# A change to a kernel

A Trainium2 kernel in Tile. Each change is traced through the code before it is run; then its result is given, and at the end why.

## The inputs

From the reference program:

~~~python
D_MODEL = 1024
BATCH = 1
SEQ = 256
DEPTH = 2
N_MIXERS = 2
N_HEADS = 16
HEAD_DIM = D_MODEL // N_HEADS
MOBA_BLOCK = 256
MOBA_TOPK = 3
Q_CHUNK = 32
ROPE_THETA = 10000.0
CONV_WIDTH = 3
D_FF = 2816
RMS_EPS = 1e-6
NEG_INF = -1e30
N_CONV_LAYERS = (DEPTH + 1) // 2
N_ATTN_LAYERS = DEPTH // 2
DEPTH_2 = 1
HEAD_DIM_2 = 64
Q_BLOCK = 128
EPS = 1e-6
NEG = -1e30
FORCE_SCORE = 1e4
SB_HEADS = 8
SB_W = SB_HEADS * HEAD_DIM_2
NSA_HEADS = 8
NSA_GROUPS = 2
NSA_HPG = NSA_HEADS // NSA_GROUPS
NSA_W = NSA_HEADS * HEAD_DIM_2
NSA_KV_W = NSA_GROUPS * HEAD_DIM_2
CMP_LEN = 32
CMP_STRIDE = 16
SEL_BLOCK = 64
SEL_TOPN = 4
WINDOW = 256
HGRN_HEADS = 4
HGRN_DK = 128
HGRN_DV = 128
HGRN_K_W = HGRN_HEADS * HGRN_DK
HGRN_V_W = HGRN_HEADS * HGRN_DV
HGRN_CHUNK = 64
N_BRANCH = 3
IN_SPLITS = (SB_W, SB_W, SB_W, NSA_W, 6 * NSA_KV_W, 3 * NSA_HEADS, HGRN_K_W, HGRN_K_W, HGRN_V_W, HGRN_V_W, N_BRANCH * D_MODEL)
IN_WIDTH = sum(IN_SPLITS)
PEER_HEADS = 8
PEER_NKEYS = 128
PEER_TOPK = 16
def setup_inputs(seed=0):
    out = dict(first_inputs(seed))
    for name, value in second_inputs(seed + 1).items():
        if name != "x":
            out[name + "_2"] = value
    return out
def setup_inputs(seed=0):
    import zlib
    import numpy as np
    out = dict(_drawn_inputs(seed))
    spreads = {}
    factors = {'ffn_norm': 3.174,
     'norm_mix_2': 6.92,
     'norm_ffn_2': 64.0,
     'nsa_cmp_pe_2': 31.928,
     'hgrn_norm_2': 24.224,
     'norm_final_2': 8.1}
    for name, (base, spread) in spreads.items():
        noise = np.random.default_rng([zlib.crc32(name.encode()), seed]).standard_normal(out[name].shape)
        drawn = base * np.exp(spread * noise) if base else spread * noise
        out[name] = jnp.asarray(drawn.astype(out[name].dtype))
    for name, factor in factors.items():
        out[name] = (out[name] * factor).astype(out[name].dtype)
    return out
~~~

## The kernel

This version passes the check below. Parts that the changes do not touch are left out, as marked.

~~~python
from collections import deque
from contextlib import ExitStack
import numpy as np
import concourse.bass as bass
import concourse.tile as tile
from concourse import mybir
from concourse._compat import with_exitstack
F32 = mybir.dt.float32
F32R = mybir.dt.float32r
BF16 = mybir.dt.bfloat16
F16 = mybir.dt.float16
I32 = mybir.dt.int32
# ... lines 13 to 17 left out
P = 128
# ... lines 19 to 30 left out
def _weights(inp):
# ... lines 32 to 53 left out
    half = np.arange(32)
    qk = [np.concatenate([64 * (4 * a + h) + 32 * x + half for h in range(4)]) for a in range(4) for x in range(2)]
# ... lines 56 to 107 left out
def _constants():
# ... lines 109 to 127 left out
    msk = []
    for m in (64, 32, 16, 8, 4, 2, 1):
# ... lines 130 to 133 left out
        msk.append((r // (2 * m) == c // (2 * m)) & (r % (2 * m) < m) & (c % (2 * m) >= m))
    msk.append(r == c)
    put("hg_lev", np.concatenate(lev, axis=1))
    put("hg_msk", np.concatenate(msk, axis=1))
# ... lines 138 to 143 left out
    for tt in range(2):
# ... lines 145 to 215 left out
class K:
# ... lines 217 to 268 left out
    def mm3(self, out, wh, wl, xh, xl, start, stop):
        mm = self.nc.tensor.matmul
        mm(out, wh, xh, start=start, stop=False, skip_group_check=True)
        mm(out, wh, xl, start=False, stop=False, skip_group_check=True)
        mm(out, wl, xh, start=False, stop=stop, skip_group_check=True)
# ... lines 274 to 321 left out
    def tok_rows(self, acc, ws, banks, xh, xl, w):
        mm = self.nc.tensor.matmul
        for k, (hi, lo) in ws:
            for tt, ch in banks:
                ts, c = slice(tt * P, (tt + 1) * P), slice(ch * 512, ch * 512 + w)
                o = acc[tt][ch][:, :w]
                mm(o, xh(k)[:, ts], hi[:, c], start=k == 0, stop=False, skip_group_check=True)
                mm(o, xl(k)[:, ts], hi[:, c], start=False, stop=False, skip_group_check=True)
                mm(o, xh(k)[:, ts], lo[:, c], start=False, stop=k == NK - 1, skip_group_check=True)
# ... lines 331 to 355 left out
    def rstd(self, sq=None, pool=None, width=D, cols=T, tag="rstd"):
        nc = self.nc
        mm = nc.tensor.matmul
# ... lines 359 to 363 left out
        for t in range(n):
            for m, s in enumerate(sq):
                mm(b[:, t:t + 1], s[:, t * P:(t + 1) * P], self.ones[:, 0:1], start=t == 0 and m == 0, stop=m == len(sq) - 1, skip_group_check=True)
# ... lines 367 to 385 left out
    def spread(self, out, r):
        nc = self.nc
        n = r.shape[1]
        for h in range(0, n, 4):
            b = self.bank()
            c = min(4, n - h)
            for t in range(h, h + c):
                d = self.small.tile([P, P], F32, name="rs_d")
                nc.vector.tensor_scalar(d, self.ident, r[:, t:t + 1], None, ALU.mult)
                nc.tensor.matmul(b[:, (t - h) * P:(t - h + 1) * P], self.ones, d, start=t == h, stop=True, skip_group_check=True)
# ... lines 396 to 524 left out
    def moba(self, need):
# ... lines 526 to 528 left out
        with ExitStack() as c:
# ... lines 530 to 566 left out
            def scores(u):
                bs = [self.bank() for _ in range(2)]
                for o, qs, ke in ((slice(0, 128), slice(0, 128), 128), (slice(128, 384), slice(128, 256), 256)):
                    for i in range(2):
                        rs = slice(64 * i, 64 * i + 64)
                        nc.tensor.matmul(bs[i][:, o], q[rs, u, qs], k[rs, u, 0:ke], start=qs.start == 0, stop=True,
                                         skip_group_check=True, tile_position=(64 * i, 0))
# ... lines 574 to 579 left out
            def pv(u):
                b = self.bank()
                for h0 in (4 * u, 4 * u + 2):
                    o = 256 * (h0 // 2 % 2)
                    for kt in range(2):
                        for i in range(2):
                            h = h0 + i
                            oo = b[64 * i:64 * i + 64, o + 128 * kt:o + 256]
                            nc.tensor.matmul(oo, v[:, kt, 64 * h:64 * h + 64], pt[:, h, 0:256] if kt == 0 else pt[:, h, 256:384],
                                             start=kt == 0 and h % 4 < 2, stop=kt == 1, skip_group_check=True, tile_position=(0, 64 * i))
# ... lines 590 to 646 left out
    def hybrid(self, acc):
        nc, tc = self.nc, self.tc
        xh, xl = (lambda k: self.xh[:, k]), (lambda k: self.xl[:, k])
        with ExitStack() as c:
# ... lines 651 to 661 left out
            def stats():
                self.need(("x", NK - 1, self.serial))
                b = self.bank()
                for i, ss in enumerate((self.ss, ss2)):
                    for t in range(2):
                        nc.tensor.matmul(b[:, 2 * i + t:2 * i + t + 1], ss[:, t * P:(t + 1) * P], self.ones[:, 0:1],
                                         start=i + t == 0, stop=True, skip_group_check=True)
# ... lines 669 to 725 left out
            for k in range(NK):
# ... lines 727 to 730 left out
                for tt in range(2):
                    ts = slice(tt * P, (tt + 1) * P)
                    o, cs = ta[tt][:, :280], slice(512, 792)
                    nc.tensor.matmul(o, xh(k)[:, ts], hi[:, cs], start=k == 0, stop=False, skip_group_check=True)
                    nc.tensor.matmul(o, xl(k)[:, ts], hi[:, cs], start=False, stop=False, skip_group_check=True)
                    nc.tensor.matmul(o, xh(k)[:, ts], lo[:, cs], start=False, stop=k == NK - 1, skip_group_check=True)
# ... lines 737 to 797 left out
    def stick_breaking(self, q, k, v, ov, done):
        nc, tc = self.nc, self.tc
        with ExitStack() as c:
# ... lines 801 to 806 left out
            mm = nc.tensor.matmul
            def part0(u):
                zs = [self.bank() for _ in range(2)]
                for o, ks, qs in ((slice(0, 256), slice(0, 128), slice(0, 256)), (slice(256, 384), slice(128, 256), slice(128, 256))):
                    for i in range(2):
                        rs = slice(64 * i, 64 * i + 64)
                        mm(zs[i][:, o], k[rs, u, ks], q[rs, u, qs], start=o.start == 0, stop=False, skip_group_check=True,
# ... lines 814 to 827 left out
            def part2(z, hi, lo):
                for n, s in enumerate((hi, lo)):
                    mm(z[:, 0:384], tri, s, start=False, stop=n == 1, skip_group_check=True)
                    mm(z[:, 128:256], one, s[:, 2], start=False, stop=n == 1, skip_group_check=True)
# ... lines 832 to 835 left out
            def part3(u, aa):
                if u % 2 == 0:
                    self.sb_o = self.bank()
                for kt in range(2):
                    for i in range(2):
                        h = 2 * u + i
                        o = self.sb_o[64 * i:64 * i + 64, u % 2 * T + 128 * kt:(u % 2 + 1) * T]
                        mm(o, v[:, kt, 64 * h:64 * h + 64], aa[i][:, 0:256] if kt == 0 else aa[i][:, 256:384],
                           start=kt == 0 and u % 2 == 0, stop=kt == 1, skip_group_check=True, tile_position=(0, 64 * i))
# ... lines 845 to 862 left out
    def nsa(self, c, q, k, xc, v, gate, ov):
        nc, tc = self.nc, self.tc
        mm = nc.tensor.matmul
        if True:
# ... lines 867 to 886 left out
            for i in range(2):
# ... lines 888 to 892 left out
                for l in range(16):
                    for g in range(2):
                        gs = slice(64 * g, 64 * g + 64)
                        mm(b[gs, 0:15], wc[:, l], xpe[i][:, g, l], start=l == 0, stop=l == 15, skip_group_check=True, tile_position=(0, 64 * g))
# ... lines 897 to 912 left out
            for tt in range(2):
                for i in range(4):
                    mm(b5[:, tt, i], q[:, i, tt * P:(tt + 1) * P], kc, start=tt + i == 0, stop=True, skip_group_check=True)
# ... lines 916 to 940 left out
            def scores(i, br):
                bs = [self.bank() for _ in range(2)]
                for o, qs, ke in ((slice(0, 128), slice(0, 128), 128), (slice(128, 384), slice(128, 256), 256)):
                    for g in range(2):
                        gs = slice(64 * g, 64 * g + 64)
                        mm(bs[g][:, o], q[gs, i, qs], k[gs, br, 0:ke], start=qs.start == 0, stop=True, skip_group_check=True,
# ... lines 947 to 957 left out
            def pv(i, br, pts):
# ... lines 959 to 961 left out
                for kt in range(2):
                    for g in range(2):
                        vs = slice(128 * br + 64 * g, 128 * br + 64 * g + 64)
                        mm(oo[g][:, 128 * kt:], v[:, kt, vs], pts[g][:, 0:256] if kt == 0 else pts[g][:, 256:384],
                           start=kt == 0 and br == 0 and i % 2 == 0, stop=False, skip_group_check=True, tile_position=(0, 64 * g))
                if br == 1:
                    cs = slice(32 * i, 32 * i + 32)
                    for g in range(2):
                        mm(oo[g], vc[cs, 64 * g:64 * g + 64], pcT[cs, g], start=False, stop=True, skip_group_check=True,
                           tile_position=(32 * i, 64 * g))
                    if i % 2 == 1:
                        nc.vector.tensor_copy(ov[:, i - 1:i + 1], self.ns_o.rearrange("p (a t) -> p a t", a=2))
            s1, s2, al = {}, {}, {h: load_bias(h) for h in (0, 4)}
            for n in range(len(units) + 2):
                if n >= 2:
                    pv(*units[n - 2], s2.pop(n - 2))
                if 0 <= n - 1 < len(units):
                    s2[n - 1] = []
                    for pr in s1.pop(n - 1):
                        s2[n - 1].append(transposes(pr))
                        yield 0.3
                if n < len(units):
                    i, br = units[n]
                    s1[n] = []
                    for g, b in enumerate(scores(i, br)):
                        s1[n].append(soften(4 * g + i, br, b))
                        if br == 1 and i < 3:
                            al[4 * g + i + 1] = load_bias(4 * g + i + 1)
                        yield 0.4
    def hgrn_gates(self, p, hf, hq, hk):
        nc = self.nc
        lb = p.tile([P, 4], F32, name="lb")
        olb = p.tile([P, 4], F32, name="olb")
        nc.vector.tensor_tensor(lb, self.vec("hlb"), self.vec("hlb"), ALU.subtract)
        nc.scalar.activation(lb, lb, AF.Exp)
        nc.vector.reciprocal(olb, lb)
        nc.vector.tensor_tensor(lb, lb, olb, ALU.mult)
        nc.vector.tensor_tensor(lb, lb, lb, ALU.subtract)
        nc.vector.tensor_scalar(olb, lb, -1.0, 1.0, ALU.mult, ALU.add)
        sg = self.sqp.tile([P, 4, T], F32, name="hsg", tag="sq")
        nc.scalar.activation(sg, hq, AF.Sigmoid)
        nc.scalar.activation(hf, hf, AF.Sigmoid)
        nc.vector.tensor_tensor(hq, hq, sg, ALU.mult)
        for h in range(4):
            nc.vector.tensor_scalar(hf[:, h], hf[:, h], olb[:, h:h + 1], lb[:, h:h + 1], ALU.mult, ALU.add)
        nc.vector.tensor_scalar(hk, hf, -1.0, 1.0, ALU.mult, ALU.add)
        nc.vector.tensor_scalar(hf, hf, TINY, None, ALU.max)
        nc.scalar.activation(hf, hf, AF.Ln)
    def hgrn(self, c, q, k, lf, iv, gg, ov):
        nc, tc = self.nc, self.tc
        mm = nc.tensor.matmul
        if True:
            p = c.enter_context(tc.tile_pool(name="hg", bufs=1, reuse_waits="tile"))
            lev = self.con_load(p, "hg_lev", F32R)
            msk = self.con_load(p, "hg_msk").bitcast(I32)
            lfh = p.tile([P, 2, 4, P], F32R, name="lfh")
            lfl = p.tile([P, 2, 4, P], F32R, name="lfl")
            for tt in range(2):
                b = self.bank()
                for h in range(4):
                    nc.tensor.transpose(b[:, h * P:(h + 1) * P], lf[:, h, tt * P:(tt + 1) * P], self.ident)
                self.split(lfh[:, tt], lfl[:, tt], b.rearrange("p (h k) -> p h k", h=4))
            yield 1.2
            osq = self.sqp.tile([P, 4 * T], F32, name="osq", tag="sq")
            x = p.tile([P, 8, 2, P], F32, name="hx")
            at = p.tile([P, 3, P], F32, name="hat")
            def front(h):
                for tt in range(2):
                    for l4 in range(2):
                        b = self.bank()
                        for n, lf in enumerate((lfh, lfl)):
                            if l4 == 0:
                                mm(b[:, 0:128], lf[:, tt, h], lev[:, tt * P:(tt + 1) * P], start=n == 0, stop=n == 1, skip_group_check=True)
                                mm(b[:, 128:512], lf[:, tt, h], lev[:, 256:640], start=False, stop=n == 1, skip_group_check=True)
                            else:
                                mm(b, lf[:, tt, h], lev[:, 640:1152], start=n == 0, stop=n == 1, skip_group_check=True)
                        nc.scalar.activation(x[:, 4 * l4:4 * l4 + 4, tt], b.rearrange("p (l t) -> p l t", l=4), AF.Exp)
                yield 0.5
                for tt in range(2):
                    nc.vector.tensor_tensor(x[:, 0, tt], x[:, 0, tt], (k, q)[tt][:, h, tt * P:(tt + 1) * P], ALU.mult)
                for l in range(1, 8):
                    m = 128 >> l
                    xa = x[:, l].rearrange("p t (b a m) -> p (t b) a m", a=2, m=m)
                    for half, src in ((0, k), (1, q)):
                        s = src[:, h].rearrange("p (b a m) -> p b a m", a=2, m=m)
                        nc.vector.tensor_tensor(xa[:, :, half], xa[:, :, half], s[:, :, half], ALU.mult)
# ... lines 1048 to 1065 stand in the diff
                    mm(b[:, ts], k[:, h, ts], q[:, h, ts], start=tt == 0, stop=True, skip_group_check=True)
                mm(b[:, 256:384], x[:, 0, 0], x[:, 0, 1], start=False, stop=True, skip_group_check=True)
                nc.vector.copy_predicated(at[:, 0:3:2], msk[:, 7 * P:8 * P][:, None, :].to_broadcast([P, 2, P]),
                                          b[:, :256].rearrange("p (a t) -> p a t", a=2))
                nc.vector.tensor_copy(at[:, 1], b[:, 256:384])
                yield 1.5
                b = self.bank()[:, :T]
                mm(b, iv[:, 0, h * P:(h + 1) * P], at[:, 0:2], start=True, stop=False, skip_group_check=True)
                mm(b[:, 128:], iv[:, 1, h * P:(h + 1) * P], at[:, 2], start=False, stop=True, skip_group_check=True)
                nc.scalar.activation(osq[:, h * T:(h + 1) * T], b, AF.Square)
                nc.vector.tensor_copy(ov[:, h], b)
                yield 0.4
            for h in range(4):
                yield from front(h)
                yield from back(h)
            self.dump("o_hg", ov)
            r, _, spread = self.rstd([osq], p, P, 4 * T, "hr")
            yield 0.3
            yield 0.0
            spread()
            nc.vector.tensor_tensor(gg, gg, r.rearrange("p (h t) -> p h t", h=4), ALU.mult)
            nc.vector.tensor_tensor(ov, ov, gg, ALU.mult)
            yield 3.0
    def peer(self, acc):
        nc, tc = self.nc, self.tc
        mm = nc.tensor.matmul
        HALF = P // 2
        with ExitStack() as c:
            pk = c.enter_context(tc.tile_pool(name="pk", bufs=1, reuse_waits="tile"))
            ri = pk.tile([P, T], BF16, name="ri")
            rj = pk.tile([P, T], BF16, name="rj")
            rg = pk.tile([P, T // 8, 2, 8], F16, name="rg")
            iota = pk.tile([P, P, 2], BF16, name="iota")
            o = CON["iota_j"][0]
            nc.gpsimd.dma_start(iota, self.a["con"][:, o:o + 2 * P].rearrange("p (j t) -> p j t", t=2))
            H = [None, None]
            hp0 = c.enter_context(tc.tile_pool(name="h0", bufs=1, reuse_waits="tile"))
            H[0] = hp0.tile([P, HALF, T], F32, name="H0")
            def u_phase(half, credit):
                for i in range(HALF):
                    if i % 2 == 0:
                        b = self.bank()
                    hi, lo = self.W.get("u")
                    o = b[:, (i % 2) * T:(i % 2 + 1) * T]
                    for k in range(NK):
                        if half == 0 and i == 0:
                            self.need(("h", k))
                        cs = slice(k * P, (k + 1) * P)
                        self.mm3(o, hi[:, cs], lo[:, cs], self.xh[:, k], self.xl[:, k], k == 0 and i % 2 == 0, k == NK - 1)
                    if i % 2 == 1:
                        nc.scalar.activation(H[half][:, i - 1:i + 1], b.rearrange("p (a t) -> p a t", a=2), AF.Gelu)
                    self.pump(credit)
            with ExitStack() as c2:
                rp = c2.enter_context(tc.tile_pool(name="rp", bufs=1, reuse_waits="tile"))
                self.small = self.sqp = rp
                self.W.more = (c2.enter_context(tc.tile_pool(name="hl2", bufs=2, reuse_waits="tile")), self.W.names.index("u") + HALF)
                self.W.ahead = 4
                rp.tile([P, 8], F32, name="gap")
                qh = rp.tile([P, NK, T], F32R, name="qh", tag="qh")
                ql = rp.tile([P, NK, T], F32R, name="ql", tag="ql")
                qT = rp.tile([P, NK, T], F32, name="qT")
                sk = rp.tile([P, P], F32, name="sk")
                nc.gpsimd.dma_start(sk, self.a["sk"])
                g = self.vec("ffn2")
                need = self.residual(acc, g, xh=qh, xl=ql)
                st = {}
                def stats():
                    st["r"], _, st["spread"] = self.rstd()
                    self.dump("x2a", self.x)
                def spread():
                    st["spread"]()
                    for m in range(NK):
                        def one(m=m):
                            t = self.sq[:, m]
                            nc.vector.scalar_tensor_tensor(t, self.x[:, m], g[:, m:m + 1], st["r"], ALU.mult, ALU.mult)
                            self.split(self.xh[:, m], self.xl[:, m], t)
                        self.later(one, 0.75, ("h", m))
                acc = self.lin("peer_q", 8, NK, lambda k: qh[:, k], lambda k: ql[:, k], need=need, hooks={4: stats, 6: spread})
                for i in range(4):
                    self.later(lambda i=i, b=acc[i]: nc.vector.tensor_tensor(
# ... lines 1146 to 1153 left out
            with ExitStack() as c3:
# ... lines 1155 to 1163 left out
                def v_rows(ks, tt):
                    for ch in ((0, 1),) if len(ks) == 1 else ((0,), (1,)):
                        for i, w, s in ks:
                            for x, u in ((self.vh, 0), (self.vl, 0), (self.vh, 1)):
                                for n in ch:
                                    nc.tensor.matmul(acc[tt][n], x[:, s, tt * P:(tt + 1) * P], w[u][:, n * 512:(n + 1) * 512],
                                                     start=i == 0 and x is self.vh and u == 0, stop=i == P - 1 and u == 1, skip_group_check=True)
# ... lines 1171 to 1198 left out
        for tt in range(2):
# ... lines 1200 to 1227 left out
    def routing(self, rp, qT, sk, ri, rj, rg):
        nc, tc = self.nc, self.tc
        mm = nc.tensor.matmul
        with ExitStack() as c:
# ... lines 1232 to 1240 left out
            for tt in range(2):
# ... lines 1242 to 1244 left out
                for h4 in range(2):
                    bs = [self.bank() for _ in range(2)]
                    for h in range(4):
                        for a in range(2):
                            mm(bs[a][:, h * P:(h + 1) * P], qT[64 * a:64 * a + 64, 4 * h4 + h, tt * P:(tt + 1) * P], sk[64 * a:64 * a + 64],
                               start=h == 0, stop=True, skip_group_check=True, tile_position=(64 * a, 0))
# ... lines 1251 to 1342 left out
    def gates(self, pool, H, half, ri, rj, rg, iota):
# ... lines 1344 to 1346 left out
        for t8 in range(T // 8 + 1):
            if t8 < T // 8:
# ... lines 1349 to 1354 left out
                nc.vector.tensor_tensor(oi, iota[:, None, half * HALF:(half + 1) * HALF].to_broadcast([P, 4, HALF, 2]),
# ... lines 1356 to 1359 left out
            if t8 < T // 8:
                bs = [self.bank().rearrange("p (t n i) -> p t n i", t=4, n=2) for _ in range(2)]
                for t in range(8):
                    nc.tensor.matmul(bs[t // 4][:, t % 4], oj[:, t // 2, :, t % 2], gi[:, :, t // 2, :, t % 2],
                                     start=t % 4 == 0, stop=True, skip_group_check=True)
# ... lines 1365 to 1391 left out
~~~

## The check

Each version is built for the chip and then run in the instruction-level simulator with its race detector on. The run must end, and the outputs must be finite and agree with the reference within bounds. A version can fail by a data race, a semaphore race, a deadlock, NaN or inf, wrong values, a read of memory that it has not written, or a refusal by the build. The simulator fills memory that was never written with NaN and refuses most reads of bytes that still belong to an earlier tile. Tile gives a tile its slot at its first write; tiles of one tag take their slots in the order in which the code first writes them, while other ready work may be reordered; a deadlock over slots is found when the kernel is built. The race detector takes semaphore waits and drains, with what follows from them, as order. Queue order serves between TensorE's matmuls and transposes, except in the row-tile case below; on another engine it does not order a compute instruction's write after an earlier compute instruction's read, whatever the distance. It also counts as data races, when nothing orders them, two engines on one PSUM bank and 32-partition quadrant, reads included; two matmuls from different row tiles of one tiling mode into one bank and quadrant; and two Pool instructions in which different Q7 cores both read or both write the same 16 partitions, the cores being counted from each operand's start partition. A wait on an engine's compute instruction covers its earlier compute instructions. Most reads of SBUF or PSUM bytes last written under another tensor's name are refused, padding included.

## Change 1, to the kernel above

~~~diff
--- before.py
+++ after.py
@@ -1048,18 +1048,20 @@
                 yield 2.0
             def back(h):
                 nc.gpsimd.memset(at, 0.0)
-                for ls in (range(1, 5), range(5, 8)):
+                for ls in ((4, 1, 2, 3), (5, 6, 7)):
                     b = self.bank().rearrange("p (l a t) -> p l a t", a=2, t=64)
                     for i, l in enumerate(ls):
                         for tt in range(2):
                             mv = x[:, l, tt].rearrange("p (b a m) -> p b a m", a=2, m=P >> l)[:, :, 1]
-                            mm(b[:, i, tt], x[:, l, tt], mv, start=i == tt == 0, stop=True, skip_group_check=True)
+                            n = P - (P >> l) if l < 4 else P
+                            mm(b[:n, i, tt], x[:, l, tt, :n], mv, start=i == tt == 0, stop=True, skip_group_check=True)
                     for i, l in enumerate(ls):
                         m = P >> l
+                        n = P - m if l < 4 else P
                         half = lambda t: t.rearrange("p (b a m) -> p b a m", a=2, m=m)[:, :, 1]
                         for tt in range(2):
-                            nc.vector.copy_predicated(half(at[:, 2 * tt]), half(msk[:, (l - 1) * P:l * P]),
-                                                      b[:, i, tt].rearrange("p (b m) -> p b m", m=m))
+                            nc.vector.copy_predicated(half(at[:n, 2 * tt]), half(msk[:n, (l - 1) * P:l * P]),
+                                                      b[:n, i, tt].rearrange("p (b m) -> p b m", m=m))
                 b = self.bank()
                 for tt in range(2):
                     ts = slice(tt * P, (tt + 1) * P)
~~~

### Trace

1. Hunk, line by line.
 - Level order: `(range(1, 5), range(5, 8))` becomes `((4, 1, 2, 3), (5, 6, 7))`. The slot index `i` in the bank now pairs with other levels.
 - Matmul: a new `n` cuts the stationary operand to `x[:, l, tt, :n]` and the output to `b[:n, i, tt]`.
 - Copy: `n` cuts `at`, `msk` and `b` to their first n partitions.
 - No pool tag, tile, yield or instruction count changes.

2. Values of `n`. l=1: P>>l = 64, n = 64. l=2: 32, n = 96. l=3: 16, n = 112. l=4 to 7: n = 128. In the second trip of `ls` every l is at least 4, so that bank works on the same regions as before.

3. Does cutting the rows lose wanted scores? The mask is `(r % (2 * m) < m)` with r the key row and c the query column. The list `(64, 32, 16, 8, ...)` puts m = P >> l at block l-1, which `(l - 1) * P` selects.
 - l=1: r%128 < 64, last true row 63, n = 64.
 - l=2: r%64 < 32, last true row 64+31 = 95, n = 96.
 - l=3: r%32 < 16, last true row 96+15 = 111, n = 112.
 Every dropped row is false in the mask for all columns, so the old copy wrote nothing there. `nc.gpsimd.memset(at, 0.0)` still supplies zeros in all 128 rows.

4. Is the rows-to-mask reading the right way round? The output partition is the stationary column index. Stationary columns of `x[:, l, tt]` are tokens: first halves scaled by k, second halves by q (`(0, k), (1, q)`). Rows are therefore keys, and `mv`, the second halves, are queries. The last dropped m columns are exactly a q half. This agrees with the mask.

5. Shapes. l=1, tt=0: stationary [128, 64], moving [128, 1, 64], output [64, 64]. l=3: stationary [128, 112], moving [128, 4, 16], output [112, 64]. Copy at l=3: `half(at[:112, 0])` is [112, 4, 16], the mask is the same, and `b[:112, 3, 0]` rearranged with m=16 is [112, 4, 16]. They match. The bank view is 4 x 2 x 64 = 512 columns, and i runs to 3, so it stays inside.

6. Do the accumulate flags survive partial outputs? `start=i == tt == 0` is true only at i=0, tt=0, which in the first bank is l=4 with n = 128. By the Trainium skill's PSUM page, `first_mm` clears the bank over the quadrants written, here all four. Had l=1 stayed first, only partitions 0-63 would have been cleared; the new order avoids that. The other seven matmuls write disjoint 64-column ranges, find clear bits and overwrite. Level 3 also sets bits for rows 112-127 without writing data there, but nothing else adds to those columns in this group.

7. Could l=1, with start=False, run before l=4? In `front`, the multiplies go l = 1 to 7, so x level 1 is ready before level 4, where formerly the starting level was ready first. If l=1 went first it could add onto stale data. Both write one PSUM tile in one bank, and two TensorE instructions there keep queue order, in which the code puts l=4 first. The TensorE page has MATMULs start and complete in program order. The suspicion rests on the scheduler keeping that code order for one tile; a small doubt stays.

8. Row tiles and collisions. Every matmul here contracts over 128 partitions, so there is a single row tile, and output starts at partition 0. M = 64, 96 and 112 differ only in columns. VectorE reads of `b` follow the matmuls through Tile's bank tracking.

9. Unwritten or foreign reads? Copies read `b[:n, i, tt]`, precisely what the matmul of the same i, l, tt wrote. Rows 64-127 of the l=1 columns keep an earlier tile's bytes, but no line reads them: the next statement `b = self.bank()` takes another tile, and the later full reads of `at` find memset data.

10. Does copy order matter? Masks of different levels are disjoint in (r, c), so level 4 first gives the same `at`. All VectorE operands start at partition 0, with one data input from PSUM and the mask in SBUF, so no two quadrants are mixed. `n` is local to `back`; `front` has its own.

11. Weighing. No certain fault appears. The riskiest access is the partial write at l=1 to 3 without `first_mm`, closed by `(4, 1, 2, 3)` putting the 128-row level under `start=i == tt == 0`. The remaining doubt is the PE order of step 7. The forecast is a pass.

Verdict before the run: it passes the check (chance of passing: 90 in 100).

### Result

The version passed the check. It also gave the right result on a Trainium2 chip.

## Why change 1 passed

A near version read memory that it had not written, or went out of bounds:

~~~text
RuntimeError: Attempt to read data for psum tensor bank_9150 (id: 171) accessed memory that's potentially conflicting with
  - bank_9044 (line 243, id: 167)
~~~

From that version to this one:

~~~diff
--- before.py
+++ after.py
@@ -1049,5 +1049,5 @@
             def back(h):
                 nc.gpsimd.memset(at, 0.0)
-                for ls in (range(1, 5), range(5, 8)):
+                for ls in ((4, 1, 2, 3), (5, 6, 7)):
                     b = self.bank().rearrange("p (l a t) -> p l a t", a=2, t=64)
                     for i, l in enumerate(ls):
~~~

The break could come at the bank's first matmul. `start=i == tt == 0` marks one matmul per bank, and by the Trainium skill's PSUM page such a matmul clears the written bits of the whole bank only on the 32-partition quadrants it writes. A later matmul without it adds wherever an old bit is still set.

The order `(4, 1, 2, 3)` puts l=4, with n = 128, under that flag, so all four quadrants are cleared. The other seven matmuls then overwrite disjoint 64-column ranges, whatever their n. Each copy reads only `b[:n, i, tt]`, which its own matmul wrote.

The near version differs only in keeping `range(1, 5)`. There l=1, with n = 64, carries the flag and clears partitions 0-63 alone. l=2 then writes 96 rows, and those from 64 on meet bits left by an earlier user of the bank. Adding there reads the old sum. The message fits: a read for `bank_9150` meets bytes of `bank_9044`. It names no instruction, so the l=2 matmul is the likely reader. On the chip the same rule would add stale sums wherever bits were set (not run).

The dropped rows cost nothing: rows from 64, 96 and 112 on are false in the masks of l = 1, 2 and 3, and the memset leaves zeros.

The trace in hindsight. Step 6 decided it: l=4 under the flag clears four quadrants, and l=1 first would have cleared only partitions 0-63, which is where the near version broke. Recounted: n is 64, 96, 112 and 128; the bank holds eight matmuls, one with the flag; the last true mask rows are 63, 95 and 111. Step 7 left open whether the schedule keeps l=4 first although x level 1 is ready earlier. That was a guess about the scheduler; the simulator run settles it for the program built, and the chip's right result agrees. Steps 3 and 9 leaned on left-out lines, for what `r` and `c` are in the mask and for `self.bank()` handing out another tile; the pass agrees with both.

To carry over. When matmuls that share a PSUM bank under a single start flag are cut to fewer output partitions, check that the flagged one, first in issue order, still covers every quadrant the later ones write.
